# A change to a kernel

A Trainium2 kernel in raw Bass. Each change is traced through the code before it is run; then its result is given, and at the end why.

## The inputs

From the reference program:

~~~python
D_MODEL = 1024
BATCH = 1
SEQ = 256
DEPTH = 1
DEC_BATCH = 8
DEC_SEQ = 1
PAST_LEN = 2048
PAGE_SIZE = 128
N_Q_HEADS = 8
N_KV_HEADS = 2
HEAD_DIM = 64
GQA_GROUP = N_Q_HEADS // N_KV_HEADS
WINDOW = 128
ATTN_BLOCK = 128
ATTN_SCALE = HEAD_DIM ** -0.5
NUM_BUCKETS = 32
MAX_DISTANCE = 128
Q_WIDTH = N_Q_HEADS * HEAD_DIM
KV_WIDTH = N_KV_HEADS * HEAD_DIM
RW_HEADS = 8
RW_HEAD = 64
RW_WIDTH = RW_HEADS * RW_HEAD
DECAY_LORA = 64
AAA_LORA = 64
GATE_LORA = 128
RW_COLS = 3 * RW_WIDTH + DECAY_LORA + AAA_LORA + GATE_LORA
RW_SPLITS = (RW_WIDTH, 2 * RW_WIDTH, 3 * RW_WIDTH, 3 * RW_WIDTH + DECAY_LORA,
             3 * RW_WIDTH + DECAY_LORA + AAA_LORA)
IN_COLS = Q_WIDTH + 2 * KV_WIDTH + RW_COLS + 2 * D_MODEL
IN_SPLITS = (Q_WIDTH, Q_WIDTH + KV_WIDTH, Q_WIDTH + 2 * KV_WIDTH,
             Q_WIDTH + 2 * KV_WIDTH + RW_COLS, Q_WIDTH + 2 * KV_WIDTH + RW_COLS + D_MODEL)
N_EXPERTS = 32
TOP_K = 4
D_EXPERT = 1024
SWIGLU_LIMIT = 7.0
SWIGLU_ALPHA = 1.702
~~~

The reference program's inputs, by name, type and shape:

~~~text
x_prompt: float32 [1, 256, 1024]
x_sample: float32 [8, 1, 1024]
cache_k: float32 [1, 8, 128, 2, 64]
cache_v: float32 [1, 8, 128, 2, 64]
state_shift: float32 [1, 8, 1792]
state_wkv: float32 [1, 8, 8, 64, 64]
c_prompt: float32 [1, 1024]
c_sample: float32 [8, 1024]
t5_table: float32 [32, 8]
w_mod: float32 [1, 1024, 6144]
b_mod: float32 [1, 6144]
norm1: float32 [1, 1024]
w_in: float32 [1, 1024, 4608]
q_norm: float32 [1, 64]
k_norm: float32 [1, 64]
sinks: float32 [1, 8]
rw_mu: float32 [1, 1792]
rw_w0: float32 [1, 512]
rw_w_w2: float32 [1, 64, 512]
rw_a0: float32 [1, 512]
rw_w_a2: float32 [1, 64, 512]
rw_w_g2: float32 [1, 128, 512]
rw_k_k: float32 [1, 512]
rw_k_a: float32 [1, 512]
rw_r_k: float32 [1, 8, 64]
rw_gn_w: float32 [1, 512]
rw_gn_b: float32 [1, 512]
w_pa: float32 [1, 512, 1024]
w_pb: float32 [1, 512, 1024]
w_o: float32 [1, 1024, 1024]
norm2: float32 [1, 1024]
w_router: float32 [1, 1024, 32]
b_router: float32 [1, 32]
w1: float32 [1, 32, 1024, 2048]
b1: float32 [1, 32, 2048]
w2: float32 [1, 32, 1024, 1024]
b2: float32 [1, 32, 1024]
~~~

## The kernel

This version passes the check below. Parts that the changes do not touch are left out, as marked.

~~~python
from contextlib import ExitStack
import numpy as np
import concourse.bass as bass
from concourse import mybir
from concourse.alu_op_type import AluOpType as ALU
F32 = mybir.dt.float32
I32 = mybir.dt.int32
U32 = mybir.dt.uint32
ACT = mybir.ActivationFunctionType
AX = mybir.AxisListType
P = 128
D = 1024
KD = D // P
NP, NS = 256, 8
T = NP + NS
TILES = [(0, 128), (128, 128), (256, NS)]
HQ, HKV, HD, GQA = 8, 2, 64, 4
WINDOW = 128
KEYS = WINDOW + 1
RW = 1792
NCH = 20
CQ, CK, CV, CR = 0, 4, 5, 6
NE, FE, C = 32, 1024, 64
NF = FE // P
MAXR = -(-T // C)
CH = 64
NCHUNK = NP // CH
RZ_SLOT = 2
SCALE = HD ** -0.5
E_HALF = float(np.exp(-0.5))
NEG = -1e30
LEVELS = [1, 2, 4, 8, 16, 32]
COMBINE_BANKS = (6, 0, 4, 6)
K_ID, K_ONE, K_II, K_BO, K_US, K_M2, K_LV, K_IO, K_IE, K_OB = (
    0, 128, 256, 384, 512, 640, 768, 1152, 1280, 1312)
K_FIRST = 256
K_HM = K_OB + KEYS
K_SL = K_HM + 4
K_HH = K_SL + 32
K_BB = K_HH + HQ
K_S4 = K_BB + NS
K_COLS = K_S4 + NE
PARAMS = [("b_mod", 48), ("norm1", 8), ("norm2", 8), ("rw_mu", 14), ("rw_w0", 4), ("rw_a0", 4),
# ... lines 44 to 49 left out
NPAR = _n
# ... lines 51 to 77 left out
class Sems(dict):
    def __init__(self, nc, ctx):
        super().__init__()
        self.nc, self.ctx = nc, ctx
    def __missing__(self, name):
        self[name] = self.ctx.enter_context(self.nc.semaphore(name))
        return self[name]
class Chain:
    def __init__(self, engine, sem):
        self.engine, self.sem, self.count, self.base = engine, sem, 0, 0
    def __call__(self, instruction):
        self.count += 1
        instruction.then_inc(self.sem, 1)
        self.engine.wait_ge(self.sem, self.base + self.count)
def build(nc, io):
    with ExitStack() as ctx:
        sem = Sems(nc, ctx)
        def sb(name, shape, dt=F32):
            return ctx.enter_context(nc.sbuf_tensor(name, shape, dt))
        ring = sb("ring", [P, 6, 8, 512])
        RZ = ring[:, RZ_SLOT:6, :, :].rearrange("p a b c -> p (a b c)")
        cst = sb("cst", [P, K_COLS])
        PT = sb("PT", [P, NCH * T])
        arena = sb("arena", [P, 16 * T + HQ * 2 * P + 14 * T])
        SG, BM = arena[:, 0:16 * T], arena[:, 16 * T:16 * T + HQ * 2 * P]
        XM = arena[:, 16 * T + HQ * 2 * P:]
        XT = sb("XT", [P, KD, T])
        HT = sb("HT", [P, KD, T])
        SQ = sb("SQ", [P, KD, T])
        XR = sb("XR", [P, 3, D])
        modT = sb("modT", [P, 48, 9])
        PC = sb("PC", [P, NPAR])
# ... lines 110 to 112 left out
        RS = sb("RS", [P, T])
        SS = sb("SS", [P, 14, NS])
# ... lines 115 to 121 left out
        def view(t, off, *shape):
            n = int(np.prod(shape))
            v = t[:, off:off + n]
            if len(shape) == 2:
                return v.rearrange("p (a b) -> p a b", b=shape[1])
            if len(shape) == 3:
                return v.rearrange("p (a b c) -> p a b c", b=shape[1], c=shape[2])
            if len(shape) == 4:
                return v.rearrange("p (a b c d) -> p a b c d", b=shape[1], c=shape[2], d=shape[3])
            return v
# ... lines 132 to 146 left out
        GG, ZR = view(PT, 6 * T, 4, T), view(PT, 10 * T, 4, NCHUNK, 2, CH)
        BON = SQ[:, 0:4, :]
        NR, KR = view(RZ, 0, 16, P), view(RZ, 2048, 16, P)
        ZU, Br, Kr = view(RZ, 4096, 16, P), view(RZ, 6144, 16, CH), view(RZ, 7168, 16, CH)
        Vr = view(SQf, 1056, 16, CH)
        X, XX = view(XM, 0, 16, CH), view(XM, 1024, 16, CH)
        Y = view(RZ, 8320, 16, CH)
        NM = [view(RZ, 14360, 16, CH), view(RZ, 13336, 16, CH)]
        XZW = view(RZ, 8320, 16, P)
        MC, G4 = view(RZ, 4096, 4, NCHUNK, CH), view(RZ, 5120, NCHUNK, 4, CH)
        N0 = view(XM, 0, 4, NCHUNK, CH)
        OT = view(XM, 1024, 4, T)
# ... lines 159 to 161 left out
        OA = view(PT, 0, 4, T)
# ... lines 163 to 165 left out
        EXP = VEC = view(XRf, 2240, 6, CH)
        SOE = view(BM, 0, P)
        OH, OG = view(PT, 0, 3, C), view(PT, 192, 3, 2 * C)
        POSM, GATE = view(PT, 576, 3, NE * MAXR + 1), view(PT, 1059, 3, NE * MAXR + 1)
        XG, GT = view(PT, 1542, 4, 2, C), view(PT, 2054, T)
        UG, UL, US_, AC = (view(PT, 2582, 4, C), view(PT, 2838, 4, C), view(PT, 3094, 4, C),
                           view(PT, 3350, NF, C))
        YS, XGR, UR = view(PT, 3862, 512), view(PT, 4374, 512), view(HTf, 0, 2, 512)
        XGf = view(PT, 1542, 512)
        YA = SQ
        LG, MSK, RNK = view(XM, 2496, 3, NE), view(XM, 2592, 3, NE), view(XM, 2688, 3, NE)
        GTE = view(XM, 2112, 3, P)
        wr, LGT, ACC = view(XM, 3168, KD, NE), view(XM, 2784, T), view(XM, 3424, T)
        Z, SQ1, MSK4 = SQ, view(PT, 2582, 2, T), view(PT, 3110, 3, 4, NE)
        CX, CL = RS[:, P:P + 136], view(PT, 2318, 2, NE)
# ... lines 181 to 190 left out
        MR, ML = RS[:, 0:P], RS[:, 0:2 * P]
        MRA = view(XRf, 0, 4, P)
        SHT = view(XRf, D, KD, 32)
        wps = view(XM, 0, 4, CH)
        ps = ctx.enter_context(nc.psum_tensor("ps", [P, 8, 512], F32))
        ID = cst[:, K_ID:K_ID + P]
        II = cst[:, K_II:K_II + P]
        BO = cst[:, K_BO:K_BO + P]
        ONE = cst[:, K_ONE:K_ONE + P]
        ext_d = nc.dram_tensor("bias_by_distance", [HQ, 384], F32, kind="Internal")
        rep_d = nc.dram_tensor("bias_rows", [HQ, P, 384], F32, kind="Internal")
        def par(name, i=0):
            return PC[:, PCOL[name] + i:PCOL[name] + i + 1]
        win = io["w_in"].rearrange("(k p) n -> p k n", p=P)
        wmod = io["w_mod"].rearrange("(k p) n -> p k n", p=P)
        wo = io["w_o"].rearrange("(k p) n -> p k n", p=P)
        stream = [("modA", wmod, 0), ("modA", wmod, 1), ("win", win, 0), ("modA", wmod, 2), ("modA", wmod, 3), ("mod", wmod, 4)]
        for j, m in zip(range(1, 5), (5, 6, 7, 8)):
            stream += [("win", win, j), ("mod", wmod, m)]
        stream += [("win", win, 5), ("win", win, 6), ("win", win, 7), ("mod", wmod, 9), ("win", win, 8),
                   ("pa", None, 0), ("pb", None, 0), ("wo", wo, 0), ("wo", wo, 1), ("mod", wmod, 10), ("mod", wmod, 11)]
        slots_of = [0, 1, 4, 2, 3] + [0, 1, 2, 3, 0, 1, 2, 0, 1] + [0, 1, 0, 1, 1, 0, 3, 2, 1, 4, 5]
        assert len(slots_of) == len(stream)
        GATE_BANK = [4, 5, 7, 5, 7, 5, 7, 5, 7, 0, 3, 3, 2]
        GATES = len(GATE_BANK)
        AFTER_RWKV = [g for g in range(14, len(stream)) if slots_of[g] >= RZ_SLOT]
        STREAM_AT = {(kind, j): g for g, (kind, _, j) in enumerate(stream)}
        def uses_before(slot, g=len(stream)):
            return slots_of[:g].count(slot)
        def half_rows(slot):
            return ring[:, slot, :, :].rearrange("p a b -> p (a b)").rearrange("p (k n) -> p k n", n=D)
        w1v = io["w1"].rearrange("e (c p k) n -> e c p k n", p=P, k=2)
        w2v = io["w2"].rearrange("e (c p k) n -> e c p k n", p=P, k=4)
        def expert_chunk(e, c):
            return w1v[e, c] if c < 4 else w2v[e, c - 4]
        def slot_tile(slot, c):
            x = ring[:, slot, :, :].rearrange("p a b -> p (a b)") if slot < 6 else arena[:, (slot - 6) * 8 * 512:(slot - 5) * 8 * 512]
            return x.rearrange("p (k n) -> p k n", n=D if c in (4, 5) else 2 * FE)
        def place(h, c):
            return (6 * h + c) % 8, (6 * h + c) // 8
        def slot_used(c, i):
            return (sem["w1_used"], 4 * i + c + 1) if c < 4 else (sem["y2_done"], 2 * i + c - 3)
        a_order = [("x", 8), ("mod4", 1), ("win1", 4), ("modT4", 1), ("mod5", 1), ("win2", 4), ("modT5", 1), ("qk", 5),
                   ("mod6", 1), ("win3", 4), ("modT6", 1), ("mod7", 1), ("win4", 4), ("modT7", 1), ("kk", 4), ("mod8", 1),
                   ("decay", 4), ("rate", 4), ("gate", 4), ("modT8", 1),
                   ("mod9", 1), ("modT9", 1), ("win8a", 1), ("cl", 1), ("ds", 2), ("win8", 2),
                   ("cm", 1), ("mod10", 1), ("mod11", 1), ("modT", 1)]
        def a_end(what):
            i = [name for name, _ in a_order].index(what)
            return sum(n for _, n in a_order[:i + 1])
        def chunk_used(g):
            kind, _, j = stream[g]
            if kind == "win" and 5 <= j < 8:
                return sem["f_done"], 4 * (j - 4)
            if kind == "modA":
                return sem["mod_a_used"], j + 1
            if (kind, j) == ("win", 0):
                return sem["mod_a_used"], 5
            if kind in ("mod", "win"):
                return sem["a_done"], a_end(f"{kind}{j}")
            if kind == "wo":
                return sem["wo_done"], 4 * j + 4
            return sem["pab_done"], KD if kind == "pa" else 2 * KD
        def by_group(x):
            return x.rearrange("p (g s d) k -> p s g (d k)", s=2, d=2)
        def pairs_apart(x):
            return x.rearrange("t (b j p) -> t b j p", b=2, j=2)
        def pairs_read(x):
            return x.rearrange("t (b p j) -> t b j p", b=2, j=2)
        block = ctx.enter_context(nc.Block())
        @block.sync
        def _(sp):
            sp.dma_start(cst[:, 0:K_FIRST], io["cst"][:, 0:K_FIRST]).then_inc(sem["ld_first"], 16)
            sp.dma_start(crow[0:1, :], io["c_prompt"]).then_inc(sem["ld_c"], 16)
            sp.dma_start(crow[1:9, :], io["c_sample"]).then_inc(sem["ld_c"], 16)
            for n, (t0, nt) in enumerate(TILES):
                src = io["x_prompt"][t0:t0 + nt, :] if n < 2 else io["x_sample"]
                sp.dma_start(XR[0:nt, n, :], src).then_inc(sem["ld_x"], 16)
            sp.dma_start(prow[0:NPAR, :], io["params"]).then_inc(sem["ld_par"], 16)
            for g, (kind, src, j) in enumerate(stream):
                slot = slots_of[g]
                if g == AFTER_RWKV[0]:
                    sp.wait_ge(sem["carry_evac"], 5)
                    sp.wait_ge(sem["sh_out"], 32)
                    sp.wait_ge(sem["st_kv"], 64)
                if uses_before(slot, g):
                    last = max(i for i in range(g) if slots_of[i] == slot)
                    sp.wait_ge(*chunk_used(last))
                if kind in ("pa", "pb"):
                    dst = ring[:, slot, :, :].rearrange("p k n -> p (k n)").rearrange("p (k n) -> p k n", n=D)
                    sp.dma_start(dst, io["w_" + kind].rearrange("(k p) n -> p k n", p=P)).then_inc(sem[f"ring{slot}"], 16)
                elif kind == "modA":
                    cols = slice(D, 2 * D) if j < 2 else slice(0, D)
                    sp.dma_start(half_rows(slot), src[:, 4 * (j % 2):4 * (j % 2) + 4, cols]).then_inc(sem[f"ring{slot}"], 16)
                else:
                    sp.dma_start(ring[:, slot, :, :], src[:, :, j * 512:j * 512 + 512]).then_inc(sem[f"ring{slot}"], 16)
                if (kind, j) == ("win", 1):
                    sp.dma_start(cst[:, K_FIRST:K_COLS], io["cst"][:, K_FIRST:K_COLS]).then_inc(sem["ld_cst"], 16)
                    sp.dma_start(tab[:, :], io["t5_table"]).then_inc(sem["ld_setup"], 16)
                    sp.dma_start(b1r, io["b1"].rearrange("(r a) f -> r (a f)", a=4)).then_inc(sem["ld_setup"], 16)
                    sp.dma_start(ssr[0:NS, :], io["state_shift"]).then_inc(sem["ld_setup"], 16)
                    sp.dma_start(LWw[0:64, :], io["rw_w_w2"]).then_inc(sem["ld_lw"], 16)
                    sp.dma_start(LWw[64:128, :], io["rw_w_a2"]).then_inc(sem["ld_lw"], 16)
                    sp.dma_start(LWg, io["rw_w_g2"]).then_inc(sem["ld_lw"], 16)
                    sp.dma_start(sinkb[:, :], io["sinks"].partition_broadcast(P).rearrange("p a b -> p (a b)")).then_inc(sem["ld_lw"], 16)
                if (kind, j) == ("win", 3):
                    sp.dma_start(kcr, io["cache_k"].rearrange("b j n -> j b n")).then_inc(sem["ld_kc"], 16)
                    sp.wait_ge(*chunk_used(STREAM_AT["win", 0]))
                    sp.dma_start(vcr, io["cache_v"].rearrange("b j n -> j b n")).then_inc(sem["ld_vc"], 16)
                if (kind, j) == ("win", 5):
                    sp.dma_start(io["k_sample"][:, 0:WINDOW - 1, :], io["cache_k"][:, 1:WINDOW, :]).then_inc(sem["st_k"], 16)
                    sp.dma_start(io["v_sample"][:, 0:WINDOW - 1, :], io["cache_v"][:, 1:WINDOW, :]).then_inc(sem["st_k"], 16)
            for c in (0, 3):
                sp.wait_ge(*chunk_used(max(i for i in range(len(stream)) if slots_of[i] == c)))
                sp.dma_start(slot_tile(c, c), expert_chunk(0, c)).then_inc(sem[f"ring{c}"], 16)
            sp.wait_ge(sem["m_ready"], KD)
            sp.wait_ge(sem["st_w"], 32)
            for c in range(2):
                sp.dma_start(slot_tile(6 + c, c), expert_chunk(1, c)).then_inc(sem[f"ring{6 + c}"], 16)
            for c in (2, 1, 4, 5):
                sp.wait_ge(*chunk_used(max(i for i in range(len(stream)) if slots_of[i] == c)))
                sp.dma_start(slot_tile(c, c), expert_chunk(0, c)).then_inc(sem[f"ring{c}"], 16)
            def load(first, e, h, c):
                slot, _ = place(h, c)
                back = 6 * h + c - 8
                sp.wait_ge(*slot_used(back % 6, first + back // 6))
                sp.dma_start(slot_tile(slot, c), expert_chunk(e + h, c)).then_inc(sem[f"ring{slot}"], 16)
            for n in range(8, 24):
                load(0, 0, n // 6, n % 6)
            with sp.Fori(1, NE // 4) as j:
                for n in range(24):
                    load(j * 4, j * 4, n // 6, n % 6)
            sp.wait_ge(sem["rounds_ready"], 1)
            rounds = sp.value_load(rounds_i[0:1, 0:1], min_val=1, max_val=MAXR)
            with sp.If(rounds > 1):
                with sp.Fori(1, rounds) as r:
                    with sp.Fori(0, NE // 4) as j:
                        for n in range(24):
                            load(r * NE + j * 4, j * 4, n // 6, n % 6)
            for n, (t0, nt) in enumerate(TILES):
                sp.wait_ge(sem["fin_evac"], n + 1)
                sp.wait_ge(sem["fin_half"], n + 1)
                dst = io["y_prompt"][t0:t0 + nt, :] if n < 2 else io["y_sample"]
                sp.dma_start(dst, fin[0:nt, n, :]).then_inc(sem["y_out"], 16)
            sp.wait_ge(sem["y_out"], 48)
        k_mod, r, vv = XMv[:, 4:8, :], XMv[:, 0:4, :], XMv[:, 8:12, :]
        def state_half(x, vh):
            return x.rearrange("b i j v k -> (b i j) v k")[:, 32 * vh:32 * vh + 32, :]
        def over_values(q):
            return VEC[:, q, :].unsqueeze(1).broadcast_to([P, 32, CH])
        def over_keys(x):
            return x.unsqueeze(2).broadcast_to([P, 32, CH])
        @block.gpsimd
        def _(pool):
# ... lines 345 to 368 left out
            def by_chunk(x):
                return x[:, :, 0:NP].rearrange("p h (c t) -> p h c t", t=CH)
# ... lines 371 to 376 left out
            parity = BO[:, 0::64].unsqueeze(1).broadcast_to([P, 32, 2])
            for q, src in enumerate((NK[:, :, NP:T], dec[:, :, :], Aa[:, :, NP:T], k_mod[:, :, NP:T], r[:, :, NP:T], vv[:, :, NP:T])):
                out = EXP[:, q, :].rearrange("p (b i s) -> p i b s", i=4, s=2)
                for i in range(4):
                    ins = pool.tensor_tensor(out[:, i], src[:, i, :].unsqueeze(2).broadcast_to([P, NS, 2]),
                                             parity[:, 0:NS, :], ALU.mult)
                chain(ins)
# ... lines 384 to 395 left out
            def level_mask(i, units):
                mask = cst[:, K_LV + 64 * i:K_LV + 64 * i + 64].unsqueeze(1).broadcast_to([P, 16, CH])
                pool.tensor_tensor(NM[i % 2][:, units, :], NR[:, units, 0:CH], mask[:, units, :], ALU.mult).then_inc(sem["nm_ready"], 1)
# ... lines 399 to 421 left out
        def _(act):
            chain = Chain(act, sem["act_chain"])
            dma = act.dma_start
            act.wait_ge(sem["ld_c"], 32)
            act.activation(csig[0:9, :], crow[0:9, :], ACT.Sigmoid).then_inc(sem["csig_ready"], 1)
            a = [0]
            def group():
                g = a[0]
                a[0] += 1
                act.wait_ge(sem["a_done"], g + 1)
                return ps[:, g % 4, 0:T]
            def group_bank():
                group()
                return ps[:, (a[0] - 1) % 4, :]
            act.wait_ge(sem["silu_ready"], 1)
            act.wait_ge(sem["ld_x"], 48)
            def row_squares(n):
                return act.activation(SQf[:, 0:D], XR[:, n, :], ACT.Square, accum_out=st[:, 70 + n:71 + n])
# ... lines 440 to 445 left out
            def project(chunks, parts=range(4)):
                for j in chunks:
                    for s in parts:
                        cc = 4 * j + s
                        if cc < NCH:
                            act.copy(PTv[:, cc, :], group()).then_inc(sem["a_evac"], 1)
                        else:
                            act.activation(SGv[:, cc - NCH, :], group(), ACT.Tanh, scale=0.5).then_inc(sem["a_evac"], 1)
            def gates(b):
                act.wait_ge(sem["f_done"], b + 1)
                act.activation(SGv[:, b, :], ps[:, GATE_BANK[b], 0:T], ACT.Tanh, scale=0.5).then_inc(sem["f_evac"], 1)
            def mod_rows(j):
                act.copy(MR, group()[:, 0:P]).then_inc(sem["a_evac"], 1)
            def mod_columns(j):
                act.copy(modT[:, 4 * j:4 * j + 4, :],
                         group()[:, 0:P].rearrange("p (a b) -> p a b", b=32)[:, :, 0:9]).then_inc(sem["a_evac"], 1)
# ... lines 462 to 510 left out
            def exponentials(g4):
                J = P if g4 < 2 else 2 * P
                act.wait_ge(sem["att_max"], g4 + 1)
                for g in range(4):
                    act.activation(Pm[:, g, 0:J + 1], Pm[:, g, 0:J + 1], ACT.Exp, bias=st[:, 4 + g:5 + g],
                                   accum_out=st[:, 8 + g:9 + g]).then_inc(sem["att_exp"], 1)
            def transposed(g4):
                for g in range(g4 // 2 + 1):
                    act.wait_ge(sem["att_pt"], (g4 if g4 < 2 else 2 * g4 - 2) + g + 1)
                    act.copy(pT[:, :, g, :], ps[:, 4 + g, :].rearrange("p (a b) -> p a b", b=P)).then_inc(sem["att_pte"], 1)
# ... lines 521 to 664 left out
        def _(pe):
            mm, tr = nc.tensor.matmul, nc.tensor.transpose
            a = [0]
            def group():
                g = a[0]
                a[0] += 1
                if g >= 4:
                    pe.wait_ge(sem["a_evac"], g - 3)
                return ps[:, g % 4, :]
            def weights(kind, j):
                g = STREAM_AT[kind, j]
                slot = slots_of[g]
                pe.wait_ge(sem[f"ring{slot}"], 16 * (uses_before(slot, g) + 1))
                return ring[:, slot, :, :]
            pe.wait_ge(sem["ld_first"], 16)
            pe.wait_ge(sem["silu_ready"], 1)
# ... lines 681 to 693 left out
            def first_modulation(q):
                slot = slots_of[STREAM_AT["modA", q]]
                pe.wait_ge(sem[f"ring{slot}"], 16)
                for k in range(4 * (q % 2), 4 * (q % 2) + 4):
                    for j in range(2):
                        for s in range(4):
                            last = mm(ps[32 * s:32 * s + 32, j, 0:P], cT[:, k, :],
                                      half_rows(slot)[:, k % 4, j * 512 + s * P:j * 512 + s * P + P], start=(k == 0), stop=(k == KD - 1))
                last.then_inc(sem["mod_a_used"], 1)
            def first_modulation_transposed(n):
                pe.wait_ge(sem["mod_a_evac"], n + 1)
                for j in range(2):
                    last = tr(ps[:, 2 + n, j * P:j * P + P], MRA[:, 2 * n + j, :], ID)
                last.then_inc(sem["setup_t"], 1)
            first_modulation(0)
            pe.wait_ge(sem["ms_ready"], 2)
            for n, (t0, nt) in enumerate(TILES):
                last = mm(ps[:, 6, t0:t0 + nt], st[0:nt, 70 + n:71 + n].broadcast_to([nt, P]), ID[0:nt, 0:nt], start=True, stop=True)
            last.then_inc(sem["ss_done"], 1)
            first_modulation(1)
            first_modulation_transposed(0)
            def modulation(j):
                w, bank = weights("mod", j), group()
                for k in range(KD):
                    for s in range(4):
                        last = mm(bank[32 * s:32 * s + 32, 0:P], cT[:, k, :], w[:, k, s * P:s * P + P], start=(k == 0), stop=(k == KD - 1))
                last.then_inc(sem["a_done"], 1)
            def modulation_transposed(j):
                bank = group()
                pe.wait_ge(sem["a_evac"], a_end(f"mod{j}"))
                tr(bank[:, 0:P], MR, ID).then_inc(sem["a_done"], 1)
            step = [0]
            def gates(steps):
                for _ in range(steps):
                    b, k = divmod(step[0], KD)
                    step[0] += 1
                    w, s = ring[:, slots_of[STREAM_AT["win", 5 + b // 4]], :, :], b % 4
                    if k == 0:
                        weights("win", 5 + b // 4)
                        same = [c for c in range(b) if GATE_BANK[c] == GATE_BANK[b]]
                        if same:
                            pe.wait_ge(sem["f_evac"], same[-1] + 1)
                    last = mm(ps[:, GATE_BANK[b], 0:T], w[:, k, s * P:s * P + P], HT[:, k, :], start=(k == 0), stop=(k == KD - 1))
                    if k == KD - 1:
                        last.then_inc(sem["f_done"], 1)
            def project(js, parts=range(4)):
                for j in js:
                    w = weights("win", j)
                    for s in parts:
                        bank = group()
                        for k in range(KD):
                            last = mm(bank[:, 0:T], w[:, k, s * P:s * P + P], HT[:, k, :], start=(k == 0), stop=(k == KD - 1))
                        last.then_inc(sem["a_done"], 1)
            w = weights("win", 0)
            def first_part(s, ks):
                for k in ks:
                    if s == 0:
                        pe.wait_ge(sem["h1_ready"], k + 1)
                    mm(ps[:, 4 + s, 0:T], w[:, k, s * P:s * P + P], SQ[:, k, :], start=(k == 0), stop=(k == KD - 1))
            first_part(0, range(KD))
            first_part(1, range(KD))
            first_modulation(2)
            first_part(2, range(KD))
            first_modulation(3)
            first_part(3, range(4))
            first_modulation_transposed(1)
            first_part(3, range(4, KD))
            pe.wait_ge(sem["h1_ready"], KD + 1)
            for k in range(KD):
                for s in range(4):
                    last = mm(ps[32 * s:32 * s + 32, 2, 2 * P:3 * P], SHT[:, k, :], w[:, k, s * P:s * P + P], start=(k == 0), stop=(k == KD - 1))
            last.then_inc(sem["mod_a_used"], 1)
            pe.wait_ge(sem["mod_a_evac"], 3)
            tr(ps[:, 3, 2 * P:3 * P], MR, ID).then_inc(sem["setup_t"], 1)
            modulation(4)
            pe.wait_ge(sem["h1_ready"], KD + 2)
            pe.wait_ge(sem["setup_ready"], 2)
            project([1])
            modulation_transposed(4)
            pe.wait_ge(sem["ld_cst"], 16)
            pe.wait_ge(sem["ld_setup"], 48)
            for i in range(4):
                last = tr(ps[:, 7, i * P:i * P + P], b1r[:, i::4], ID)
            for i in range(14):
                tr(ps[:, 5, NS * i:NS * i + NS], ssr[0:NS, i * P:i * P + P], ID[0:NS, 0:NS])
            pe.wait_ge(sem["tab_ready"], 1)
            mm(ps[0:NS * HQ, 5, 256:256 + KEYS], tabx[0:NE, :], cst[0:NE, K_OB:K_OB + KEYS],
               start=True, stop=True).then_inc(sem["setup_t"], 1)
            modulation(5)
            project([2])
            modulation_transposed(5)
            pe.wait_ge(sem["qksq_ready"], 1)
            for i in range(5):
                mm(group()[:, 0:T], BO, XRf[:, i * T:i * T + T], start=True, stop=True).then_inc(sem["a_done"], 1)
            for j, m in ((3, 6), (4, 7)):
                modulation(m)
                project([j])
                modulation_transposed(m)
            pe.wait_ge(sem["kksq_ready"], 1)
            for hp in range(4):
                mm(group()[:, 0:T], BO, SQ[:, hp, :], start=True, stop=True).then_inc(sem["a_done"], 1)
            modulation(8)
            pe.wait_ge(sem["ms_ready"], 1)
            pe.wait_ge(sem["setup_ready"], 3)
            for i in range(4):
                if i >= 2:
                    pe.wait_ge(sem["sh_evac"], i - 1)
                for c in range(4 * i, min(4 * i + 4, 14)):
                    last = tr(ps[0:9, 6 + i % 2, (c % 4) * P:(c % 4) * P + P], PTv[:, CR + c, NP - 1:T], ID)
                last.then_inc(sem["sh_t"], 1)
            pe.wait_ge(sem["qk_ready"], 1)
            for n, (t0, nt) in enumerate(TILES):
                last = tr(ps[0:nt, 5, n * P:n * P + P], PTv[:, CV, t0:t0 + nt], ID)
            last.then_inc(sem["kvrow_done"], 1)
            for kv, (t0, nt) in enumerate(TILES[1:]):
                pe.wait_ge(sem["sh_evac"], 3 + kv)
                mm(ps[:, 6 + kv, 0:T], II[64 * kv:64 * kv + 64, :], PTv[64 * kv:64 * kv + 64, CK, :], start=True, stop=True)
                tr(ps[0:nt, 6 + kv, T:T + P], PTv[:, CK, t0:t0 + nt], ID).then_inc(sem["kvrow_done"], 1)
            pe.wait_ge(sem["ld_lw"], 64)
# ... lines 813 to 828 left out
            def scores(g4):
                n, kv = g4 // 2, g4 % 2
                J = P if n == 0 else 2 * P
                for g in range(GQA):
                    h = GQA * kv + g
                    s = h % 2
                    last = mm(ps[:, 2 * (g4 % 2) + s, (g // 2) * J:(g // 2) * J + J],
                              PTv[64 * s:64 * s + 64, h // 2, n * P:n * P + P], kd[64 * s:64 * s + 64, kv, 0:J],
                              start=True, stop=True)
                last.then_inc(sem["att_s"], 1)
            def probabilities(g4):
                pe.wait_ge(sem["att_p"], g4 + 1)
                for jt in range(g4 // 2 + 1):
                    if g4:
                        pe.wait_ge(sem["att_pte"], g4 if g4 < 2 else 2 * g4 - 2)
                    if (g4, jt) == (2, 1):
                        pe.wait_ge(sem["f_evac"], 8)
                    for g in range(GQA):
                        last = tr(ps[:, 4 + jt, g * P:g * P + P], Pm[:, g, jt * P:jt * P + P], ID)
                    last.then_inc(sem["att_pt"], 1)
            def values(g4):
                n, kv = g4 // 2, g4 % 2
                pe.wait_ge(sem["att_pte"], g4 + 1 if n == 0 else 2 * g4)
                if g4:
                    pe.wait_ge(sem["att_oe"], g4)
                for g in range(GQA):
                    s = g % 2
                    for jt in range(n + 1):
                        last = mm(ps[64 * s:64 * s + 64, 6, (g // 2) * P:(g // 2) * P + P], vr[:, jt, 64 * kv:64 * kv + 64],
                                  pT[:, g, jt, :], start=(jt == 0), stop=(jt == n))
                last.then_inc(sem["att_o"], 1)
# ... lines 860 to 899 left out
            def other(h, par):
                return 1 - par if h // 2 % 2 else par
            def token_rows(i):
# ... lines 903 to 907 left out
                for hp in range(4):
                    if mat == 0:
# ... lines 910 to 913 left out
                        continue
                    src = [Bh[:, hp, n * P:n * P + P], Kh[:, hp, n * P:n * P + P], XMv[:, 8 + hp, n * P:n * P + P]][mat - 1]
                    last = tr(ps[:, i % 4, hp * P:hp * P + P], src, ID)
                last.then_inc(sem["row_done"], 1)
            token_rows(0)
# ... lines 919 to 940 left out
            def half(x, par):
                return x[64 * par:64 * par + 64]
            quads = [(h + d, par) for h in (0, 1, 4, 5) for d in (0, 2) for par in range(2)]
            def in_group(h):
                return 2 * (h // 4) + h % 2
            def group_out(to, n, h, lo):
                col = lo + in_group(h) * CH
                return ps[64 * to:64 * to + 64, 4 * n + h // 2 % 2, col:col + CH]
# ... lines 949 to 1019 left out
            def head_chunk(bank, h, c):
                col = (h // 2) * 2 * CH + (c // 2) * CH
                s = h % 2
                return ps[64 * s:64 * s + 64, bank + c % 2, col:col + CH]
            def rows_of(M, h, c, lo, hi):
                return M[64 * (c % 2):64 * (c % 2) + 64, 8 * (c // 2) + h, lo:hi]
# ... lines 1026 to 1088 left out
            def mixer(q, ks):
                w = weights(("pa", "pb")[q], 0).rearrange("p k n -> p (k n)").rearrange("p (k n) -> p k n", n=D)
                for k in ks:
                    if KD * q + k >= 4:
                        pe.wait_ge(sem["pab_evac"], KD * q + k - 3)
                    for i in range(4):
                        last = mm(ps[:, k % 4, 0:T], w[:, i, k * P:k * P + P], (OA, OT)[q][:, i, :], start=(i == 0), stop=(i == 3))
                    last.then_inc(sem["pab_done"], 1)
# ... lines 1097 to 1105 left out
            def rows(k, tiles):
                for n in tiles:
                    t0, nt = TILES[n]
                    bank = 2 * n + k // 4 if n < 2 else 6 - k // 4
                    last = tr(ps[0:nt, bank, (k % 4) * P:(k % 4) * P + P], Z[:, k, t0:t0 + nt], ID)
                return last
            def logits(ks):
                for k in ks:
                    last = mm(ps[32 * (k % 4):32 * (k % 4) + NE, 7, 0:T], wr[:, k, :], Z[:, k, :], start=(k < 4), stop=(k >= 4))
                return last
            for k in range(KD):
                w = weights("wo", k // 4)
                if k >= 2:
                    pe.wait_ge(sem["x1_ready"], 2 * k - 2)
# ... lines 1120 to 1148 left out
            def gate2(j, ks):
                w = weights("mod", j)
                for k in ks:
                    for s in range(4):
                        last = mm(ps[32 * s:32 * s + 32, 7, (j - 10) * P:(j - 9) * P], cT[:, k, :], w[:, k, s * P:s * P + P],
                                  start=(k == 0), stop=(k == KD - 1))
                if k == KD - 1:
                    last.then_inc(sem["a_done"], 1)
# ... lines 1157 to 1167 left out
            def gather():
                for n, rows_in in enumerate((P, P, NS + 1)):
                    for s in range(2):
                        last = mm(ps[64 * s:64 * s + 64, 0, :], OH[0:rows_in, n, :], XR[0:rows_in, n, s * 512:s * 512 + 512],
                                  start=(n == 0), stop=(n == 2))
                last.then_inc(sem["xr_done"], 1)
            def gather_transposed():
                for k in range(4):
                    last = tr(ps[:, 5, k * P:k * P + P], XGR[:, k * P:k * P + P], ID)
                last.then_inc(sem["xg_done"], 1)
            def scatter_transposed(src):
                for n, (t0, nt) in enumerate(TILES):
                    last = tr(ps[:, 1, t0:t0 + nt], src[0:nt, n, :], ID[0:nt, 0:nt])
                last.then_inc(sem["gt_done"], 1)
            def combine(n):
                pe.wait_ge(sem["ys_evac"], n + 1)
                pe.wait_ge(sem["gt_evac"], n + 1)
                pe.wait_ge(sem["comb_used"], n * 4 + 1)
                for p, bank in enumerate(COMBINE_BANKS):
                    if p == 3:
                        pe.wait_ge(sem["comb_used"], n * 4 + 2)
                    for s in range(2):
                        last = mm(ps[:, bank + s, 0:T], YS[64 * s:64 * s + 64, p * P:p * P + P], GT[64 * s:64 * s + 64, :],
                                  start=True, stop=True)
                    last.then_inc(sem["comb_done"], 1)
# ... lines 1193 to 1207 left out
            def expert(j, h):
                i = j * 4 + h
                pe.wait_ge(sem["xg_evac"], i + 1)
                for c in range(4):
                    slot, turns = place(h, c)
                    pe.wait_ge(sem[f"ring{slot}"], j * 48 + 16 * (before[slot] + turns + 1))
                    for k in (2 * c, 2 * c + 1):
                        for hh in range(2):
                            for lin in range(2):
                                last = mm(ps[64 * lin:64 * lin + 64, 2 + hh, :], XG[:, k % 4, k // 4, :],
                                          slot_tile(slot, c)[:, k % 2, lin * FE + hh * 512:lin * FE + hh * 512 + 512],
                                          start=(k == 0), stop=(k == KD - 1))
                    last.then_inc(sem["w1_used"], 1)
                def hidden_transposed(hh):
                    pe.wait_ge(sem["ur_evac"], 2 * i + hh + 1)
                    for f in range(4):
                        last = tr(ps[:, 2 + hh, f * P:f * P + P], UR[:, hh, f * P:f * P + P], ID)
                    last.then_inc(sem["ut_done"], 1)
# ... lines 1226 to 1235 left out
                for c in (4, 5):
                    slot, turns = place(h, c)
                    pe.wait_ge(sem[f"ring{slot}"], j * 48 + 16 * (before[slot] + turns + 1))
                    pe.wait_ge(sem["ac_ready"], i * 2 + c - 3)
                    for f in range(4 * (c - 4), 4 * (c - 4) + 4):
                        for hh in range(2):
                            last = mm(ps[64 * hh:64 * hh + 64, 4, :], AC[:, f, :], slot_tile(slot, c)[:, f % 4, hh * 512:hh * 512 + 512],
                                      start=(f == 0), stop=(f == NF - 1))
                    last.then_inc(sem["y2_done"], 1)
# ... lines 1245 to 1250 left out
            def outputs(p, tiles):
                for n in tiles:
                    t0, nt = TILES[n]
                    for s in range(2):
                        last = tr(ps[0:nt, 2 * n + s if n < 2 else 6 + s, p * P:p * P + P], XT[:, 4 * s + p, t0:t0 + nt], ID)
                return last
# ... lines 1257 to 1274 left out
        def _(dve):
            v = nc.vector
            chain = Chain(dve, sem["dve_chain"])
            def done(instruction, name, value):
                instruction.then_inc(sem[name], 1)
                dve.wait_ge(sem[name], value)
            v.memset(epsc[:, 0:1], 1e-6)
            v.memset(epsc[:, 1:2], 64e-5)
            v.memset(st[:, 70:73], 1.0)
            dve.wait_ge(sem["ld_c"], 32)
            dve.wait_ge(sem["csig_ready"], 1)
            v.tensor_tensor(crow[0:9, :], crow[0:9, :], csig[0:9, :], ALU.mult).then_inc(sem["silu_ready"], 1)
# ... lines 1287 to 1289 left out
            def add_bias(lo, hi):
                return modT[:, lo:hi, :], PC[:, PCOL["b_mod"] + lo:PCOL["b_mod"] + hi].unsqueeze(2).broadcast_to([P, hi - lo, 9])
# ... lines 1292 to 1307 left out
            def first_columns(lo, bank):
                out, bias = add_bias(lo, lo + KD)
                chain(v.tensor_tensor(out, ps[:, bank, 0:2 * P].rearrange("p (a b) -> p a b", b=32)[:, :, 0:9], bias, ALU.add))
# ... lines 1311 to 1316 left out
            for k in range(KD):
                v.scalar_tensor_tensor(out=SQ[:, k, 0:NP], in0=XT[:, k, 0:NP], scalar=A1[:, k, 0:1], in1=RS[:, 0:NP],
                                       op0=ALU.mult, op1=ALU.mult).then_inc(sem["h1_ready"], 1)
            dve.wait_ge(sem["setup_t"], 4)
            first_columns(0, 3)
            v.tensor_copy(SHT[:, :, 0:9], modT[:, 0:KD, :]).then_inc(sem["h1_ready"], 1)
            dve.wait_ge(sem["h1_ready"], KD + 1)
            v.tensor_tensor(HT[:, :, NP:T], sample, modT[:, 0:KD, 1:9], ALU.add)
            for k in range(KD):
                last = v.tensor_scalar(HT[:, k, 0:NP], SQ[:, k, 0:NP], modT[:, k, 0:1], None, ALU.add)
            last.then_inc(sem["h1_ready"], 1)
            dve.wait_ge(sem["setup_t"], 5)
            qs = SSf[:, 0:36].rearrange("p (a b) -> p a b", b=9)
# ... lines 1330 to 1343 left out
            def mix(lo, hi, order):
                M, F = XMv[:, lo:hi, :], PTv[:, CR + lo:CR + hi, :]
                v.tensor_tensor(M[:, :, 1:NP], F[:, :, 0:NP - 1], F[:, :, 1:NP], ALU.subtract)
                v.tensor_scalar(M[:, :, 0:1], F[:, :, 0:1], -1.0, None, ALU.mult)
                chain(v.tensor_tensor(M[:, :, NP:T], SS[:, lo:hi, :], F[:, :, NP:T], ALU.subtract))
                for i in order:
                    ins = v.scalar_tensor_tensor(out=XMv[:, i, :], in0=XMv[:, i, :], scalar=par("rw_mu", i), in1=PTv[:, CR + i, :],
                                                 op0=ALU.mult, op1=ALU.add)
                    if i == 13:
                        done(ins, "mixed", 1)
                    elif i == order[-1]:
                        chain(ins)
            dve.wait_ge(sem["a_evac"], a_end("win2"))
# ... lines 1357 to 1406 left out
            def sinks(g4):
                J = P if g4 < 2 else 2 * P
                chain(v.tensor_copy(Pm[:, :, J:J + 1], sinkb[:, 4 * (g4 % 2):4 * (g4 % 2) + 4].unsqueeze(2)))
# ... lines 1410 to 1412 left out
            def att_out(g4):
                n, kv = g4 // 2, g4 % 2
                dve.wait_ge(sem["att_o"], g4 + 1)
                done(v.tensor_copy(OA[:, 2 * kv:2 * kv + 2, n * P:n * P + P],
                                   ps[:, 6, 0:2 * P].rearrange("p (a b) -> p a b", b=P)), "att_oe", g4 + 1)
            for g4 in range(4):
                n, kv = g4 // 2, g4 % 2
                J = P if n == 0 else 2 * P
                b0 = 2 * (g4 % 2)
                dve.wait_ge(sem["att_s"], g4 + 1)
                S = ps[:, b0:b0 + 2, 0:2 * J].rearrange("p s (j q) -> p s j q", q=J)
# ... lines 1424 to 1471 left out
            for kv in range(HKV):
                for s in range(2):
                    src = ps[64 * s:64 * s + 64, 5 + kv, 0:32].rearrange("p (b j s) -> p s j b", j=2, s=2)[:, s]
                    ins = v.tensor_copy(OA[64 * s:64 * s + 64, 2 * kv:2 * kv + 2, NP:T], src)
                    if kv and s:
                        done(ins, "smp_att", 5)
# ... lines 1478 to 1480 left out
            def sample_output(part):
                hs = slice(16 * (part % 2), 16 * (part % 2) + 16)
                if part < 2:
                    chain(v.tensor_tensor(T2[:, hs, :], S0[:, hs, :], VEC[:, 4, :].unsqueeze(1).broadcast_to([P, 16, CH]), ALU.mult))
                else:
                    chain(v.tensor_reduce(so[:, hs], T2[:, hs, :], AX.X, ALU.add))
            def bonus():
                done(v.tensor_tensor(SOE.rearrange("p (g v) -> p g v", v=32), so.unsqueeze(1).broadcast_to([P, 4, 32]),
                                     cst[:, K_HM:K_HM + 4].unsqueeze(2).broadcast_to([P, 4, 32]), ALU.mult), "soe_ready", 1)
                dve.wait_ge(sem["bon_evac"], 4)
                chain(v.tensor_tensor(BON, BON, vv, ALU.mult))
# ... lines 1492 to 1495 left out
            def bank(i):
                return ps[:, i, :].rearrange("p (a b) -> p a b", b=CH)
            dve.wait_ge(sem["sh_out"], 32)
            for n in range(2):
                hs = slice(8 * n, 8 * n + 8)
                for q, (M, name) in enumerate(((NR, "nr_ready"), (KR, "kr_ready"))):
                    dve.wait_ge(sem["ab_done"], 2 * n + q + 1)
                    src = ps[:, 4 + 2 * q:6 + 2 * q, :].rearrange("p s (h c) -> p s h c", c=P)
                    done(v.tensor_tensor(M[:, hs, :].rearrange("p (h s) c -> p s h c", s=2), src,
                                         M2.rearrange("p (h s) c -> p s h c", s=2), ALU.mult), name, n + 1)
                done(v.tensor_tensor(NM[0][:, hs, :], NR[:, hs, 0:CH], mask, ALU.mult), "nm0_ready", n + 1)
# ... lines 1507 to 1539 left out
            def chunks(b):
                return ps[:, b, :].rearrange("p (h c k) -> p h c k", c=2, k=CH)
            dve.wait_ge(sem["carry_done"], 1)
            for q in range(2):
                R_ = ZR[:, :, q::2, 1, :]
# ... lines 1545 to 1550 left out
            for c in range(NCHUNK):
                G = G4[:, c, :, :]
                if c:
                    dve.wait_ge(sem["gm_done"], c)
                    chain(v.tensor_tensor(G, ps[:, 7, 0:4 * CH].rearrange("p (a b) -> p a b", b=CH), N0[:, :, c, :], ALU.add))
                src = G if c else N0[:, :, 0, :]
                done(v.tensor_tensor(G, src, pcol[:, :, c:c + 1].broadcast_to([P, 4, CH]), ALU.mult), "g_ready", c + 1)
            dve.wait_ge(sem["o_done"], NCHUNK)
            OTc = OT[:, :, 0:NP].rearrange("p h (c t) -> p h c t", t=CH)
            for q in range(2):
                chain(v.tensor_copy(OTc[:, :, q::2, :], chunks(4 + q)))
            for c in range(1, NCHUNK):
                src = ps[:, 6 if c < 3 else 3, (c - 1) % 2 * 256:(c - 1) % 2 * 256 + 256].rearrange("p (h k) -> p h k", k=CH)
                ins = v.tensor_tensor(OTc[:, :, c, :], src, OTc[:, :, c, :], ALU.add)
                if c == NCHUNK - 1:
                    done(ins, "ot_ready", 1)
# ... lines 1567 to 1573 left out
            def attention_mixed(ks):
                for k in ks:
                    dve.wait_ge(sem["pab_done"], k + 1)
                    done(v.scalar_tensor_tensor(out=HT[:, k, :], in0=SGv[:, k, :], scalar=1.0, in1=ps[:, k % 4, 0:T],
                                                op0=ALU.add, op1=ALU.mult), "pab_evac", k + 1)
# ... lines 1579 to 1604 left out
            for k in range(KD):
                dve.wait_ge(sem["wo_done"], k + 1)
                src = ps[:, 4 + k % 2, :]
                chain(v.tensor_tensor(x1s, src[:, NP:T], modT[:, 16 + k, 1:9], ALU.mult))
                v.scalar_tensor_tensor(out=XT[:, k, 0:NP], in0=src[:, 0:NP], scalar=modT[:, 16 + k, 0:1],
                                       in1=XT[:, k, 0:NP], op0=ALU.mult, op1=ALU.add).then_inc(sem["x1_ready"], 1)
                done(v.tensor_tensor(XT[:, k, NP:T], XT[:, k, NP:T], x1s, ALU.add), "x1_ready", 2 * k + 2)
# ... lines 1612 to 1615 left out
            IE = cst[:, K_IE:K_IE + NE]
# ... lines 1617 to 1625 left out
            def tiles(step):
                for n, (_, nt) in enumerate(TILES):
                    ins = step(n, nt)
                chain(ins)
# ... lines 1630 to 1650 left out
            IO = cst[:, K_IO:K_IO + C]
            IO2 = cst[:, K_IO:K_IO + 2 * C]
            def gather_slots(col):
                v.tensor_tensor(OH[:, 0:2, :], IO.unsqueeze(1).broadcast_to([P, 2, C]), POSM[:, 0:2, col].broadcast_to([P, 2, C]), ALU.is_equal)
                return v.tensor_scalar(OH[0:NS + 1, 2, :], IO[0:NS + 1, :], cst[0:NS + 1, K_BB:K_BB + 1], POSM[0:NS + 1, 2, col],
                                       ALU.mult, ALU.is_equal)
            def scatter_slots(col):
                for n, (_, nt) in enumerate(TILES):
                    v.tensor_scalar(OG[0:nt, n, :], IO2[0:nt, :], POSM[0:nt, n, col], GATE[0:nt, n, col], ALU.is_equal, ALU.mult)
# ... lines 1660 to 1678 left out
            def accumulate(n):
                dve.wait_ge(sem["comb_used"], n * 4 + 1)
                for p, bank in enumerate(COMBINE_BANKS):
                    dve.wait_ge(sem["comb_done"], n * 4 + p + 1)
                    v.tensor_tensor(YA[:, p::4, :], ps[:, bank:bank + 2, 0:T], YA[:, p::4, :], ALU.add).then_inc(sem["comb_used"], 1)
# ... lines 1684 to 1729 left out
def _io(nc, inputs):
    def a(name):
        return np.ascontiguousarray(inputs[name])
# ... lines 1733 to 1743 left out
    lay["params"] = np.concatenate([a(name).reshape(rows, P) for name, rows in PARAMS[:-2]]
                                   + [np.tile(a(name).reshape(1, HD), (1, 2)) for name, _ in PARAMS[-2:]])
# ... lines 1746 to 1750 left out
OUTS = [("y_prompt", (NP, D), (1, NP, D)), ("y_sample", (NS, D), (NS, 1, D)),
# ... lines 1752 to 1755 left out
def kernel(**inputs):
# ... lines 1757 to 1760 left out
    for name, x in _io(nc, inputs).items():
        arrays["in_" + name] = x
        io[name] = nc.dram_tensor("in_" + name, x.shape, mybir.dt.from_np(x.dtype), kind="ExternalInput").ap()
    for name, shape, _ in OUTS:
        io[name] = nc.dram_tensor("out_" + name, shape, F32, kind="ExternalOutput").ap()
# ... lines 1766 to 1769 left out
~~~

## The check

Each version is built for the chip and then run in the instruction-level simulator with its race detector on. The run must end, and the outputs must be finite and agree with the reference within bounds. A version can fail by a data race, a semaphore race, a deadlock, NaN or inf, wrong values, a read of memory that it has not written, or a refusal by the build. The simulator fills memory that was never written with NaN and refuses most reads of bytes that still belong to an earlier tile.

## Change 1, to the kernel above

~~~diff
--- before.py
+++ after.py
@@ -282,6 +282,9 @@
                 elif kind == "modA":
                     cols = slice(D, 2 * D) if j < 2 else slice(0, D)
                     sp.dma_start(half_rows(slot), src[:, 4 * (j % 2):4 * (j % 2) + 4, cols]).then_inc(sem[f"ring{slot}"], 16)
+                elif (kind, j) == ("win", 0):
+                    sp.dma_start(ring[:, slot, 0:4, :], src[:, 0:4, 0:512]).then_inc(sem["ld_win0"], 16)
+                    sp.dma_start(ring[:, slot, 4:8, :], src[:, 4:8, 0:512]).then_inc(sem[f"ring{slot}"], 16)
                 else:
                     sp.dma_start(ring[:, slot, :, :], src[:, :, j * 512:j * 512 + 512]).then_inc(sem[f"ring{slot}"], 16)
                 if (kind, j) == ("win", 1):
@@ -744,20 +747,25 @@
                         for k in range(KD):
                             last = mm(bank[:, 0:T], w[:, k, s * P:s * P + P], HT[:, k, :], start=(k == 0), stop=(k == KD - 1))
                         last.then_inc(sem["a_done"], 1)
-            w = weights("win", 0)
+            w = ring[:, slots_of[STREAM_AT["win", 0]], :, :]
             def first_part(s, ks):
                 for k in ks:
-                    if s == 0:
-                        pe.wait_ge(sem["h1_ready"], k + 1)
                     mm(ps[:, 4 + s, 0:T], w[:, k, s * P:s * P + P], SQ[:, k, :], start=(k == 0), stop=(k == KD - 1))
-            first_part(0, range(KD))
-            first_part(1, range(KD))
+            pe.wait_ge(sem["ld_win0"], 16)
+            for k in range(4):
+                pe.wait_ge(sem["h1_ready"], k + 1)
+                for s in range(4):
+                    first_part(s, [k])
+            weights("win", 0)
+            pe.wait_ge(sem["h1_ready"], KD)
+            first_part(0, range(4, KD))
             first_modulation(2)
-            first_part(2, range(KD))
+            first_part(1, range(4, KD))
+            first_part(2, range(4, KD))
             first_modulation(3)
-            first_part(3, range(4))
+            first_part(3, range(4, 6))
             first_modulation_transposed(1)
-            first_part(3, range(4, KD))
+            first_part(3, range(6, KD))
             pe.wait_ge(sem["h1_ready"], KD + 1)
             for k in range(KD):
                 for s in range(4):
~~~

### Trace

1. The hunks, in order.
 - Hunk 1 (sync): the ("win", 0) load becomes two DMAs. Rows 0:4 of the slot go under a new semaphore `ld_win0`, rows 4:8 under `ring{slot}`.
 - Hunk 2a (tensor): `w = weights("win", 0)` becomes a bare view of the ring slot, with no wait.
 - Hunk 2b: the per-k `h1_ready` wait leaves `first_part`. A loop over k = 0..3 waits on `h1_ready` k+1 and runs s = 0..3, so PSUM banks 4 to 7 are open together.
 - Hunk 2c: `weights("win", 0)` and a wait for `h1_ready` KD precede k = 4..7.
 - Hunk 2d: the order around `first_modulation(2)`, `first_modulation(3)` and `first_modulation_transposed(1)` shifts.

2. Hunk 1, slot and shapes. `stream` puts ("win", 0) at index 2 and `slots_of[2]` is 4. The destinations `ring[:, 4, 0:4, :]` and `ring[:, 4, 4:8, :]` are [128, 4, 512], and the sources `src[:, 0:4, 0:512]` and `src[:, 4:8, 0:512]` match. Together they cover the eight k rows once. Column base is j * 512 = 0, as in the old line. The kind is "win", so the earlier `pa`/`pb` and `modA` branches do not take it; ("win", 1) still reaches `else`.

3. Hunk 1, semaphore values. Does ring4 still count 16 per use? Only the second DMA adds to it, so it reaches 16 after win0, and `weights` asks for 16 * (0 + 1) = 16. The next printed stream use of slot 4 is mod10, index 23, asking for 32. The count is kept. `ld_win0` gets a single +16 from one DMA, and its wait is 16. The Trainium skill's DMA engines page says that only the full 16 means all data landed and that two DMAs in flight on one semaphore can fill each other's count; here each half has its own semaphore, so a wait cannot be met by the wrong half.

4. Who reads the two halves, and after which wait?
 - k = 0..3 matmuls on `w[:, k, ...]` come after `pe.wait_ge(sem["ld_win0"], 16)`.
 - k = 4..7 come after `weights("win", 0)`, which waits ring4 >= 16.
 - The SHT matmuls, `w[:, k, s * P:s * P + P]` for k = 0..7, come later on the same queue, after both waits.
 The printed code shows no other reader of win0.

5. Can slot 4 be overwritten early? `chunk_used(STREAM_AT["win", 0])` is `mod_a_used` >= 5. The increments are one per `first_modulation(0..3)`, making 4, and one on the last SHT matmul, making 5. That matmul follows every `first_part` call in the new order also. The skill's TensorE page states that matmuls start and complete in program order, so value 5 covers every read of the slot. Since the tensor engine waited for `ld_win0`, the first half's DMA is also ordered before any later load there. For slots 0 to 3, modA thresholds are 1, 2, 3, 4; their increments keep their order.

6. Accumulation. Four groups are now open at once. `first_part(s, [k])` writes `ps[:, 4 + s, 0:T]`, T = 264 fp32 = 1056 bytes, inside one 2 KiB bank. At k = 0 banks 4, 5, 6, 7 each get start=True; would one start clear another's bits? The skill's PSUM page says the cleared zero region is only the bank containing the output, so the groups are independent. First trip k = 0: four starts. Middle trip k = 3: four adds. Then s = 0, 1, 2 run k = 4..7, and s = 3 runs 4, 5 then 6, 7, with stop at k = 7. Each s sums eight products once.
 The interposed `first_modulation(2)` and `(3)` write banks 0 and 1, and `first_modulation_transposed(1)` writes bank 3. None touches 4 to 7.

7. `h1_ready`. Is `SQ[:, k]` ready when read? DVE increments once per k after writing `SQ[:, k, 0:NP]`. The loop waits for 1, 2, 3, 4, then `h1_ready` KD = 8 precedes k = 4..7. Formerly s = 1..3 relied on the s = 0 pass having waited to 8; now each s at k < 4 sits behind the wait for that k. The sample columns NP:T of SQ are written in omitted lines; at k = 0 the old code read them after `h1_ready` >= 1 too, and the new s = 1..3 reads at k = 0 use the same threshold and the same column range as that s = 0 read. No new byte is exposed.

8. Banks 5, 6, 7 are now written from `h1_ready` >= 1 rather than >= 8. Does an earlier reader of them remain? Bank 6 holds the broadcast of `st[:, 70 + n]`, `mm(ps[:, 6, t0:t0 + nt], ...)` with `ss_done`. It yields RS, and the first SQ instruction takes `in1=RS[:, 0:NP]`; the read that forms RS therefore precedes `h1_ready` 1 by data. The DVE loop between increments 1 and 8 reads XT, A1 and RS, all SBUF, so it touches no bank. Uses of 5 or 7 in the omitted lines 681 to 693 cannot be seen; the x groups go through `group()`, which returns banks 0 to 3. The parameters and modulation that feed A1 must be out of PSUM before the first h1 instruction. Nothing printed reads banks 5 to 7 in that gap.

9. Consumers. Does anything take banks 4 to 7 on a signal that used to come after more matmuls? `mod_a_used` 3 now follows only s = 0 complete, where earlier s = 0 and 1 were. Its printed use is the refill of slot 2. DVE waits `setup_t` 4 and reads bank 3 through `first_columns(0, 3)`, then waits `setup_t` 5 before `qs`. The fifth increment is on the transpose into bank 3 after SHT, hence after every `first_part`. The evacuating lines 1330 to 1343 are omitted, but they lie after that wait. Later tensor writes to banks 5 and 7 stay behind `setup_ready` 2, unchanged.

10. Deadlock. SP issues indices 0 to 4 with no slot wait, both win0 halves included, so `ld_win0` and ring4 complete regardless of the tensor engine. `h1_ready` 8 needs `ss_done` and `first_modulation_transposed(0)`, both ahead on the tensor queue. The old s = 0 pass also demanded 8 before `first_modulation(2)`. DVE's `setup_t` 4 wait comes after its eight increments. No cycle forms.

11. Weighing. The new order is a regrouping of the same 32 matmuls. The riskiest access is the early write to banks 5 to 7, above all bank 6; it is closed by `in1=RS[:, 0:NP]` before `h1_ready` 1. The early read of ring rows 0:4 is closed by `pe.wait_ge(sem["ld_win0"], 16)`. A remaining doubt is an unseen ACT or DVE read of bank 5 or 7. The forecast is a pass.

Verdict before the run: it passes the check (chance of passing: 90 in 100).

### Result

The version passed the check.

## Why change 1 passed

A near version failed with a semaphore race:

~~~text
SemaphoreRace: SP (I-61) increments semaphore 101:ld_c from 32 to 48 and is not ordered after Activation (I-777)'s wait for it >= 32, which can be met by SP (I-53) (incremented it to 16), SP (I-54) (incremented it to 32) and also by SP (I-54) (incremented it to 32) and this update: on hardware the wait may pass after either.
~~~

From that version to this one:

~~~diff
--- before.py
+++ after.py
@@ -284,5 +284,5 @@
                     sp.dma_start(half_rows(slot), src[:, 4 * (j % 2):4 * (j % 2) + 4, cols]).then_inc(sem[f"ring{slot}"], 16)
                 elif (kind, j) == ("win", 0):
-                    sp.dma_start(ring[:, slot, 0:4, :], src[:, 0:4, 0:512]).then_inc(sem["ld_c"], 16)
+                    sp.dma_start(ring[:, slot, 0:4, :], src[:, 0:4, 0:512]).then_inc(sem["ld_win0"], 16)
                     sp.dma_start(ring[:, slot, 4:8, :], src[:, 4:8, 0:512]).then_inc(sem[f"ring{slot}"], 16)
                 else:
@@ -752,5 +752,5 @@
                 for k in ks:
                     mm(ps[:, 4 + s, 0:T], w[:, k, s * P:s * P + P], SQ[:, k, :], start=(k == 0), stop=(k == KD - 1))
-            pe.wait_ge(sem["ld_c"], 48)
+            pe.wait_ge(sem["ld_win0"], 16)
             for k in range(4):
                 pe.wait_ge(sem["h1_ready"], k + 1)
~~~

The riskiest point was the new completion signal for half of the win0 tile. The line that keeps it right is `.then_inc(sem["ld_win0"], 16)`, paired with `pe.wait_ge(sem["ld_win0"], 16)`: one DMA, one increment of 16, one printed wait.

The near version counted the half on `ld_c`, which the `c_prompt` and `c_sample` loads already bring to 32. That made 48. The message names the update from 32 to 48 by SP (I-61), and an Activation wait for >= 32 that can be met by I-53 and I-54, or by I-54 and this update. The only Activation wait on `ld_c` in the printed code is `act.wait_ge(sem["ld_c"], 32)`, ahead of the sigmoid of `crow[0:9, :]`. It could then pass with the `c_prompt` row not landed.

The deciding rule is in the message, and the Trainium skill's DMA engines page agrees: DMAs in flight that share a semaphore can fill each other's count.

The rest holds by code. Banks 4 to 7 each hold one group, and the PSUM page limits a start's clearing to its own bank. `h1_ready` k+1, then KD, precedes each SQ read. `weights("win", 0)` precedes rows 4 to 7, and the fifth `mod_a_used` still follows every read of the slot.

The trace in hindsight. Step 3 decided it: a separate `ld_win0` with a single +16 and a wait for 16, ring4 at 16 for win0 and 32 for mod10. The near version's failure is the case that step excluded.

Recounted: slot 4 at indices 2 and 23; `mod_a_used` 4 + 1 = 5; 264 × 4 = 1056 bytes; 4 × 8 = 32 matmuls; `setup_t` 4 read after eight `h1_ready` increments.

Steps 7, 8 and 9 rested partly on left-out lines: the writer of SQ's sample columns, the formation of RS from bank 6, other uses of banks 5 and 7, and the two earlier `setup_t` increments. The pass settles these for the simulator only; the chip was not run.

To carry over. When a load is split in two so that matmuls can start on the first half, check that the half's semaphore is not one on which another wait expects a lower count from other DMAs in flight. Check too that the accumulation groups now open together, each with its own start, lie in different PSUM banks or in different 32-partition quadrants of one bank.
